# A change to a kernel

A Trainium2 kernel in raw Bass for eight cores. Each change is traced through the code before it is run; then its result is given, and at the end why.

## The inputs

From the reference program:

~~~python
D_MODEL = 1024
BATCH = 4
SEQ = 8192
DEPTH = 1
HEAD_DIM = 64
ATTN_HEADS = 8
KV_HEADS = 2
Q_PER_KV = ATTN_HEADS // KV_HEADS
WINDOW = 128
BLOCK = 128
ATTN_WIDTH = ATTN_HEADS * HEAD_DIM
KV_WIDTH = KV_HEADS * HEAD_DIM
POOL_WINDOWS = (2, 4, 8, 16)
POOL_GROUPS = len(POOL_WINDOWS)
POOL_WIDTH = D_MODEL - ATTN_WIDTH
POOL_GROUP_DIM = POOL_WIDTH // POOL_GROUPS
MIX_WIDTH = ATTN_WIDTH + POOL_WIDTH
IN_WIDTH = ATTN_WIDTH + 2 * KV_WIDTH + POOL_WIDTH
D_FF = ((8 * D_MODEL // 3 + 127) // 128) * 128
N_MOD = 9
ALPHA = (2.0 * DEPTH) ** 0.25
BETA = (8.0 * DEPTH) ** -0.25
LN_EPS = 1e-5
NEG_INF = -1e30
kernel_name = "hybrid_swa_sink_pool_macaron_deepnorm_adaln"
def setup_inputs(seed: int = 0) -> dict:
    key = jax.random.key(seed)
    ks = jax.random.split(key, 24)
    L, D, F = DEPTH, D_MODEL, D_FF
    nrm = lambda k, shape, s: jax.random.normal(k, shape, jnp.float32) * s
    col_scale = jnp.concatenate([
        jnp.ones((ATTN_WIDTH + KV_WIDTH,), jnp.float32),
        jnp.full((KV_WIDTH + POOL_WIDTH,), BETA, jnp.float32)])
    return {
        "x": nrm(ks[0], (BATCH, SEQ, D), 1.0),
        "c": nrm(ks[1], (BATCH, D), 1.0),
        "w_ada": nrm(ks[2], (L, D, N_MOD * D), 0.5 * D ** -0.5),
        "b_ada": nrm(ks[3], (L, N_MOD * D), 0.02),
        "ffn1_w_gate": nrm(ks[4], (L, D, F), D ** -0.5),
        "ffn1_w_up": nrm(ks[5], (L, D, F), BETA * D ** -0.5),
        "ffn1_w_down": nrm(ks[6], (L, F, D), BETA * F ** -0.5),
        "ln1_g": 1.0 + nrm(ks[7], (L, D), 0.02),
        "ln1_b": nrm(ks[8], (L, D), 0.02),
        "w_in": nrm(ks[9], (L, D, IN_WIDTH), D ** -0.5) * col_scale,
        "attn_sinks": nrm(ks[10], (L, ATTN_HEADS), 0.5),
        "pool_w_mix": nrm(ks[11], (L, POOL_GROUPS, POOL_GROUP_DIM, POOL_GROUP_DIM), POOL_GROUP_DIM ** -0.5),
        "pool_scale": 1.0 + nrm(ks[12], (L, POOL_WIDTH), 0.1),
        "w_out": nrm(ks[13], (L, MIX_WIDTH, D), BETA * MIX_WIDTH ** -0.5),
        "ln2_g": 1.0 + nrm(ks[14], (L, D), 0.02),
        "ln2_b": nrm(ks[15], (L, D), 0.02),
        "ffn2_w_gate": nrm(ks[16], (L, D, F), D ** -0.5),
        "ffn2_w_up": nrm(ks[17], (L, D, F), BETA * D ** -0.5),
        "ffn2_w_down": nrm(ks[18], (L, F, D), BETA * F ** -0.5),
        "ln3_g": 1.0 + nrm(ks[19], (L, D), 0.02),
        "ln3_b": nrm(ks[20], (L, D), 0.02),
    }
~~~

## The kernel

This version passes the check below. Parts that the changes do not touch are left out, as marked.

~~~python
import numpy as np
import ml_dtypes
from contextlib import ExitStack
import concourse.bass as bass
import concourse.mybir as mybir
from concourse.bass_utils import run_bass_kernel_spmd
F32 = mybir.dt.float32
BF16 = mybir.dt.bfloat16
U16 = mybir.dt.uint16
ALU = mybir.AluOpType
AF = mybir.ActivationFunctionType
AX = mybir.AxisListType
D = 1024
FF = 2816
NFC = 22
NGRP = 11
SEQ = 8192
TOK_OWN = 4096
NB_ALL = 33
TOK_IN = TOK_OWN + 128
ALPHA = 2.0 ** 0.25
LN_EPS = 1e-5
EPS_POST = LN_EPS / (ALPHA * ALPHA)
NEG = -1e30
POOL_WINDOWS = (2, 4, 8, 16)
ENG = ("pe", "act", "dve", "pool", "sp")
class Buf:
    def __init__(self, name, lo=None, hi=None):
        self.name = name
        self.lo, self.hi = lo, hi
        self.last_w = None
        self.readers = {}
        self.over = ()
        self.one = False
class Op:
    __slots__ = ("eng", "fn", "reads", "writes", "dur", "dma", "nbytes", "waits", "lag", "soft")
    def __init__(self, eng, fn, reads=(), writes=(), dur=0.1, dma=None, nbytes=0, waits=(), lag=0.0):
        self.lag = lag
        self.soft = 0.0
        self.eng, self.fn, self.dur, self.dma, self.nbytes, self.waits = eng, fn, dur, dma, nbytes, waits
        self.reads, self.writes = reads, writes
class Prog:
    def __init__(self, nc, es):
        self.nc, self.es = nc, es
        self.sems = {e: es.enter_context(nc.semaphore("s_" + e)) for e in ENG}
        self.cnt = {e: 0 for e in ENG}
        self.dcnt = {}
        self.q = {e: [] for e in ENG}
        self.waited = {e: {} for e in ENG}
        self.fin = {}
        self.free_at = {e: 0.0 for e in ENG}
        self.dma_at = {e: 0.0 for e in ENG}
        self.sw = []
        self.bufs = []
    def new_sem(self, name):
        self.sems[name] = self.es.enter_context(self.nc.semaphore(name))
        self.dcnt[name] = 0
        return name
    def buf(self, name, lo=None, hi=None):
        b = Buf(name, lo, hi)
        if lo is not None:
            b.over = [o for o in self.bufs if o.lo < hi and lo < o.hi]
            for o in b.over:
                o.over = list(o.over) + [b]
            self.bufs.append(b)
        return b
    def needs(self, op):
        need = {}
        def add(ev):
            if ev is not None and need.get(ev[0], 0) < ev[1]:
                need[ev[0]] = ev[1]
        for b in op.reads:
            add(b.last_w)
            if b.one:
                for kv in b.readers.items():
                    add(kv)
        for b in op.writes:
            add(b.last_w)
            for kv in b.readers.items():
                add(kv)
            for o in b.over:
                add(o.last_w)
                for kv in o.readers.items():
                    add(kv)
        for ev in op.waits:
            add(ev)
        return need
    def start(self, op):
        t = max(self.free_at[op.eng], op.soft)
        for ev in self.needs(op).items():
            if ev[0] == op.eng:
                continue
            f = self.fin[ev] + 0.1
            if op.lag and ev[0] not in ENG:
                f += op.lag
            if f > t:
                t = f
        return t
    def emit(self, op):
        t = self.start(op)
        eng = op.eng
        for b in op.reads:
            assert b.last_w is not None, b.name
        wl = []
        for k, v in self.needs(op).items():
            if k == eng and eng == "pe":
                continue
            if self.waited[eng].get(k, 0) >= v:
# ... lines 109 to 111 left out
        if op.dma is not None:
            self.dcnt[op.dma] += 16
            ev = (op.dma, self.dcnt[op.dma])
            if eng == "pool":
                if len(self.sw) >= 16:
                    t = max(t, self.sw[-16])
                self.free_at[eng] = t + 0.9
            else:
                self.free_at[eng] = t + 0.4
            t0 = max(self.dma_at[eng], t)
            busy = any(self.dma_at[o] > t0 for o in ENG if o != eng)
            self.dma_at[eng] = t0 + op.nbytes / (150e3 if busy else 285e3)
            self.fin[ev] = self.dma_at[eng] + 2.5
            if eng == "pool":
                self.sw.append(self.fin[ev])
        else:
            self.cnt[eng] += 1
            ev = (eng, self.cnt[eng])
            self.free_at[eng] = t + op.dur
            self.fin[ev] = t + op.dur + (0.2 if eng == "pe" else 0.05)
        self.q[eng].append((wl, op.fn, ev))
        for b in op.reads:
            if b.readers.get(ev[0], 0) < ev[1]:
                b.readers[ev[0]] = ev[1]
        for b in op.writes:
            b.last_w = ev
            b.readers = {}
        return ev
    def flush(self, block):
        qs, sems = self.q, self.sems
        def mk(eng):
            def body(e):
                for wl, fn, ev in qs[eng]:
                    for k, v in wl:
                        e.wait_ge(sems[k], v)
                    ins = fn(e)
                    ins.then_inc(sems[ev[0]], 1 if ev[0] in ENG else 16)
            return body
        block.tensor(mk("pe"))
        block.scalar(mk("act"))
        block.vector(mk("dve"))
        block.gpsimd(mk("pool"))
        block.sync(mk("sp"))
class Ring:
    gives = 0
    def __init__(self, items):
        self.free = list(items)
    def take(self):
        return self.free.pop(0) if self.free else None
    def give(self, x):
        self.free.append(x)
        Ring.gives += 1
class Sched:
    def __init__(self, P):
        self.P = P
        self.live = []
        self.flags = set()
        self.last = None
    def spawn(self, gen, prio):
        self.live.append([gen, None, prio])
        Ring.gives += 1
    def run(self):
        P = self.P
        while self.live:
            moved = True
            while moved:
                moved = False
                before = (len(self.flags), Ring.gives)
                for s in list(self.live):
                    if s[1] is None:
# ... lines 182 to 185 left out
                        except StopIteration:
                            self.live.remove(s)
                            moved = True
                moved = moved or before != (len(self.flags), Ring.gives)
            best = None
            for s in self.live:
                if s[1] is None or any(b.last_w is None for b in s[1].reads):
                    continue
                k = (round(P.start(s[1]), 2), s[2])
# ... lines 195 to 207 left out
def build_program():
    nc = bass.Bass("TRN2", target_bir_lowering=False)
    def din(name, shape, dt=F32):
        return nc.dram_tensor(name, list(shape), dt, kind="ExternalInput").ap()
# ... lines 212 to 229 left out
    out_c = nc.dram_tensor("out_c", [TOK_OWN, D], F32, kind="ExternalOutput").ap()
    scr_gu = nc.dram_tensor("scr_gu", [NGRP, 128, 8, 2, 256], BF16).ap()
    scr_d = nc.dram_tensor("scr_d", [2, 3, 128, 8, 512], BF16).ap()
    scr_win = nc.dram_tensor("scr_win", [128, 8, 1280], BF16).ap()
    scr_woa = nc.dram_tensor("scr_woa", [128, 4, D], BF16).ap()
    scr_wmo = nc.dram_tensor("scr_wmo", [128, 4, D], BF16).ap()
    scr_x1 = nc.dram_tensor("scr_x1", [TOK_IN, D], F32).ap()
    with ExitStack() as es:
        P = Prog(nc, es)
        S = Sched(P)
        flags = S.flags
        arena = es.enter_context(nc.sbuf_tensor("t_arena", [128, 207872 // 2], BF16))
        def view(lo, shape, dt=BF16):
            n = 1
            for s in shape:
                n *= s
            nb = n * (4 if dt == F32 else 2)
            ap = arena[:, lo // 2:(lo + nb) // 2]
            if dt != BF16:
                ap = ap.bitcast(dt)
            if len(shape) == 2:
                ap = ap.rearrange("p (a b) -> p a b", b=shape[1])
            elif len(shape) == 3:
                ap = ap.rearrange("p (a b c) -> p a b c", b=shape[1], c=shape[2])
            return ap
        class Tile:
            def __init__(self, name, lo, shape, dt=BF16):
                n = 1
                for s in shape:
                    n *= s
                self.ap = view(lo, shape, dt)
                self.buf = P.buf(name, lo, lo + n * (4 if dt == F32 else 2))
                self.name = name
                self.sem_name = None
                self.ring = None
            def sem(self):
                if self.sem_name is None:
                    self.sem_name = P.new_sem("d_" + self.name)
                return self.sem_name
        def sb(name, shape, dt=F32):
            return es.enter_context(nc.sbuf_tensor("t_" + name, list(shape), dt))
        G, W, A0, A1 = 0, 90112, 135168, 152064
        H0, H1, X0, N0, L0 = 168960, 175104, 181248, 193536, 199680
        ident = sb("ident_bf", [128, 128], BF16)
        masks = sb("masks", [128, 3, 128], BF16)
        negf = sb("negf", [128, 128])
        negsink = sb("negsink", [128, 8])
        sinkt = sb("sinkt", [128, 8])
        msc = sb("msc", [128, 6, 8])
        biasp = sb("biasp", [128, 72])
        pscale = sb("pscale", [128, 4])
        ct = sb("ct", [128, 8])
        csb = sb("csb", [128, 8], BF16)
        mhalf = sb("mhalf", [128, 4])
        NST = 8
        stt = sb("stt", [128, NST, 16])
        sgt = sb("sg", [128, 2, 384], BF16)
        att_s = sb("att_s", [128, 2, 4, 8])
        print("sbuf bytes remaining/partition:", nc.sbuf_bytes_remaining)
        B_const, B_cs, B_mh = P.buf("const"), P.buf("cs"), P.buf("mhalf")
        B_msc = [P.buf(f"msc{i}") for i in range(6)]
        B_sink = P.buf("sink")
        s_const, s_ct, B_ct = P.new_sem("d_const"), P.new_sem("d_ct"), P.buf("ct")
        ps = [es.enter_context(nc.psum_tensor(f"ps{i}", [128, 512], F32)) for i in range(8)]
        class Bank:
            def __init__(self, i):
                self.f = ps[i]
                self.h = ps[i][:].bitcast(BF16)
                self.buf = P.buf(f"ps{i}")
                self.buf.one = True
        banks = [Bank(i) for i in range(8)]
        FB = Ring(banks[0:4])
        XB = Ring(banks[4:8])
        def take(ring):
            while True:
                x = ring.take()
                if x is not None:
                    return x
                yield None
        def until(*keys):
            while not all(k in flags for k in keys):
                yield None
        st_ring = Ring([(stt[:, i, :], P.buf(f"st{i}")) for i in range(NST)])
        sg_ring = Ring([(sgt[:, i, :], P.buf(f"sg{i}")) for i in range(2)])
        xs1 = [Tile(f"xt{i}", X0 + i * 4096, [1024], F32) for i in range(3)]
        XR = Ring(xs1)
        NR = Ring([Tile(f"n2b{i}", N0 + i * 2048, [1024]) for i in range(3)])
        def dmaq(eng, out, in_, tile_sem, reads=(), writes=(), nbytes=0, waits=()):
            return Op(eng, lambda e: e.dma_start(out=out, in_=in_), reads, writes, 0.1, tile_sem, nbytes, waits)
        def mm_n(n):
            return max(n / 2400.0, 0.065)
        class HT:
            def __init__(self, name, lo):
                self.ap = view(lo, [8, 384])
                self.bufs = [P.buf(f"{name}_{k}", lo + k * 768, lo + (k + 1) * 768) for k in range(8)]
        class AT:
            def __init__(self, name, lo):
                self.ap = view(lo, [NFC, 384])
                self.bufs = [P.buf(f"{name}_{k}", lo + k * 768, lo + (k + 1) * 768) for k in range(NFC)]
        hTs = [HT("hT0", H0), HT("hT1", H1)]
        aTs = [AT("aT0", A0), AT("aT1", A1)]
        def ln_stats(src, B_src, eps):
            st, B_st = yield from take(st_ring)
            for h in range(2):
                yield Op("dve", lambda e, h=h: e.bn_stats(out=st[:, h * 6:h * 6 + 6], in_=src[:, h * 512:(h + 1) * 512]),
                         [B_src], [B_st], 0.69)
            yield Op("dve", lambda e: e.bn_aggr(out=st[:, 12:14], in_=st[:, 0:12]), [B_st], [B_st], 0.21)
            yield Op("dve", lambda e: e.tensor_scalar_add(out=st[:, 14:15], in0=st[:, 13:14], scalar1=eps), [B_st], [B_st], 0.15)
            yield Op("pool", lambda e: e.tensor_tensor(out=st[:, 14:15], in0=st[:, 14:15], in1=mhalf[:, 0:1], op=ALU.pow),
                     [B_st, B_mh], [B_st], 1.0)
            yield Op("dve", lambda e: e.tensor_scalar(out=st[:, 15:16], in0=st[:, 12:13], scalar1=st[:, 14:15], scalar2=-1.0,
                                                      op0=ALU.mult, op1=ALU.mult), [B_st], [B_st], 0.21)
            return st, B_st
        def act_affine(out, src, st, reads, writes, dur=1.24):
            return Op("act", lambda e: e.activation(out=out, in_=src, func=AF.Identity, scale=st[:, 14:15], bias=st[:, 15:16]),
                      reads, writes, dur)
        def mod_block(load, n2, key, keep=None):
            if keep is None:
                x = yield from take(XR)
                yield load(x)
            else:
                x = keep
            st, B_st = yield from ln_stats(x.ap, x.buf, LN_EPS)
            while not n2:
                yield None
            yield act_affine(n2[0].ap, x.ap, st, [x.buf, B_st], [n2[0].buf])
            st_ring.give((st, B_st))
            if keep is None:
                XR.give(x)
            flags.add(key)
        def hT_evac(bk, kcs, T, hT, mi, key, j, r):
            kc = kcs
            out, src = hT.ap[:, kc, 0:T], bk.h[:, j * 384:j * 384 + T]
            sc, bi = msc[:, 2 * mi + 1, kc:kc + 1], msc[:, 2 * mi, kc:kc + 1]
            rd = [bk.buf, B_msc[2 * mi], B_msc[2 * mi + 1]]
            if r % 2 == 0:
                yield Op("act", lambda e: e.activation(out=out, in_=src, func=AF.Identity, scale=sc, bias=bi), rd, [hT.bufs[kc]], 0.68)
            else:
                yield Op("dve", lambda e: e.tensor_scalar(out=out, in0=src, scalar1=sc, scalar2=bi, op0=ALU.mult, op1=ALU.add),
                         rd, [hT.bufs[kc]], 0.55)
            flags.add(key)
        def free_when(ring, item, *keys):
            yield from until(*keys)
            ring.give(item)
        def transposes(n2s, hT, mi, tag, prio):
            T = len(n2s) * 128
            for r in range(4):
                bk = yield from take(XB)
                def tr(e, r=r, bk=bk):
                    for j in range(2):
                        for b, n2 in enumerate(n2s):
                            ins = e.transpose(out=bk.h[:, j * 384 + b * 128:j * 384 + (b + 1) * 128],
                                              in_=n2.ap[:, (2 * r + j) * 128:(2 * r + j + 1) * 128], identity=ident[:])
                    return ins
                yield Op("pe", tr, [n2.buf for n2 in n2s] + [B_const], [bk.buf], 0.07 * 2 * len(n2s))
                for j in range(2):
                    S.spawn(hT_evac(bk, 2 * r + j, T, hT, mi, (tag, "ev", 2 * r + j), j, r), 0)
                S.spawn(free_when(XB, bk, (tag, "ev", 2 * r), (tag, "ev", 2 * r + 1)), 0)
            for n2 in n2s:
                NR.give(n2)
            yield from until(*[(tag, "ev", k) for k in range(8)])
            flags.add(tag + ("hT",))
        def load_block(dram, gb, rd=()):
            def mk(x):
                return dmaq("sp", x.ap, dram[gb * 128:(gb + 1) * 128, :], x.sem(), rd, [x.buf], 524288)
            return mk
        def take_n2(k, box):
            while len(NR.free) < k:
                yield None
            n2s = [NR.take() for _ in range(k)]
            for b, n2 in zip(box, n2s):
                b.append(n2)
            Ring.gives += 1
            return n2s
        def pre_ffn1(t, hT, gate=()):
            yield from until("mh", *gate)
            box = [[] for _ in range(3)]
            for i in range(3):
                S.spawn(mod_block(load_block(x_c, 3 * t + i), box[i], ("n1", t, i)), 2)
            n2s = yield from take_n2(3, box)
            yield from until(*[("n1", t, i) for i in range(3)])
            yield from transposes(n2s, hT, 0, ("t1", t), 2)
        wgu = [Tile(f"wgu{j}", G + j * 8192, [8, 2, 256]) for j in range(NGRP)]
        wd1 = [Tile(f"wd{k}", W + k * 2048, [1024]) for k in range(NFC)]
        def silu_evac(fc, bg, bu, aT, T, key):
            sg, B_sg = yield from take(sg_ring)
            yield Op("act", lambda e: e.activation(out=sg[:, 0:T], in_=bg.f[:, 0:T], func=AF.Silu), [bg.buf], [B_sg], 0.19 + T / 1200)
            FB.give(bg)
            yield Op("dve", lambda e: e.tensor_tensor(out=aT.ap[:, fc, 0:T], in0=bu.f[:, 0:T], in1=sg[:, 0:T], op=ALU.mult),
                     [bu.buf, B_sg], [aT.bufs[fc]], (T + 130) / 960)
            FB.give(bu)
            sg_ring.give((sg, B_sg))
            flags.add(key)
        def ffn_mm(bk, w, gu, s2, hT, T):
            def mm(e):
                for kc in range(8):
                    ins = e.matmul(bk.f[:, 0:T], lhsT=w.ap[:, kc, gu, s2 * 128:(s2 + 1) * 128], rhs=hT.ap[:, kc, 0:T],
                                   start=(kc == 0), stop=(kc == 7))
                return ins
            return Op("pe", mm, [w.buf] + hT.bufs, [bk.buf], 8 * mm_n(T))
        def gateup1(pairs, tag):
            for fc in range(NFC):
                w = wgu[fc // 2]
                for q, (hT, aT) in enumerate(pairs):
                    bg = yield from take(FB)
                    yield ffn_mm(bg, w, 0, fc % 2, hT, 384)
                    bu = yield from take(FB)
                    yield ffn_mm(bu, w, 1, fc % 2, hT, 384)
                    S.spawn(silu_evac(fc, bg, bu, aT, 384, (tag, "aT", q, fc)), 0)
                if fc % 2 == 1:
                    flags.add((tag, "slot", fc // 2))
            flags.add((tag, "gu"))
        def ln_tail(x, lnt, eps, key, store=None):
            st, B_st = yield from ln_stats(x.ap, x.buf, eps)
            yield act_affine(x.ap, x.ap, st, [x.buf, B_st], [x.buf])
            st_ring.give((st, B_st))
            yield Op("dve", lambda e: e.tensor_tensor(out=x.ap, in0=x.ap, in1=lnt[0].ap, op=ALU.mult), [x.buf, lnt[0].buf], [x.buf], 1.23)
            yield Op("pool", lambda e: e.tensor_tensor(out=x.ap, in0=x.ap, in1=lnt[1].ap, op=ALU.add), [x.buf, lnt[1].buf], [x.buf], 2.35)
            if store is not None:
                yield store(x)
                if key[0] == "out":
                    out_events.append(S.last)
                (x.ring or XR).give(x)
            flags.add(key)
        ln1 = [Tile("ln1g", L0, [1024], F32), Tile("ln1b", L0 + 4096, [1024], F32)]
        ln3 = [Tile("ln3g", L0, [1024], F32), Tile("ln3b", L0 + 4096, [1024], F32)]
        ln2 = [Tile("ln2g", G + 65536, [1024], F32), Tile("ln2b", G + 69632, [1024], F32)]
        XH = Ring([Tile("xh1", H1, [1024], F32)])
        for x in XH.free:
            x.ring = XH
        B_x1 = [P.buf(f"x1_{g}") for g in range(NB_ALL)]
        out_events = []
        def load_ln(lnt, i, gate=()):
            yield from until(*gate)
            for k, src in enumerate((lng_d[i], lnb_d[i])):
                yield dmaq("sp", lnt[k].ap, src.partition_broadcast(128), lnt[k].sem(), (), [lnt[k].buf], 524288)
        def add_evac(bk, x, h, key, ring=None):
            yield Op("dve", lambda e: e.tensor_tensor(out=x.ap[:, h * 512:(h + 1) * 512], in0=bk.f[:], in1=x.ap[:, h * 512:(h + 1) * 512],
                                                      op=ALU.add), [bk.buf, x.buf], [x.buf], 0.69)
            (ring or FB).give(bk)
            flags.add(key)
        def res_load(load, box, ring=None):
            x = yield from take(ring or XR)
            yield load(x)
            box.append(x)
        def after(gen, *keys):
            yield from until(*keys)
            yield from gen
        def down_first(aT):
            boxes = [[] for _ in range(3)]
            bks = []
            for i in range(6):
                ring = FB if i < 4 else XB
                bks.append(((yield from take(ring)), ring))
            for fc in range(NFC):
                if fc == NFC // 2:
                    for b in range(3):
                        S.spawn(res_load(load_block(x_c, b), boxes[b]), 2)
                def mm(e, fc=fc):
                    for b in range(3):
                        for h in range(2):
                            ins = e.matmul(bks[2 * b + h][0].f[:], lhsT=aT.ap[:, fc, b * 128:(b + 1) * 128],
                                           rhs=wd1[fc].ap[:, h * 512:(h + 1) * 512], start=(fc == 0), stop=(fc == NFC - 1))
                    return ins
                yield Op("pe", mm, [aT.bufs[fc], wd1[fc].buf], [b[0].buf for b in bks], 6 * mm_n(512))
            for b in range(3):
                while not boxes[b]:
# ... lines 497 to 499 left out
                def store(x, gb=b):
                    return dmaq("sp", scr_x1[gb * 128:(gb + 1) * 128, :], x.ap, x.sem(), [x.buf], [B_x1[gb]], 524288)
                S.spawn(after(ln_tail(boxes[b][0], ln1, EPS_POST, ("x1", b), store), ("ev1", 0, b, 0), ("ev1", 0, b, 1)), 1)
            flags.add(("S0", "down", 0))
        def down1(t, aT, tag):
            for b in range(3):
                gb = 3 * t + b
                box = []
                S.spawn(res_load(load_block(x_c, gb), box, XH if tag == "S9" and b == 1 else XR), 2)
                for h in range(2):
                    bk = yield from take(FB)
                    for part in range(2):
                        def mm(e, part=part, h=h, bk=bk, b=b):
                            for fc in range(part * 11, part * 11 + 11):
                                ins = e.matmul(bk.f[:], lhsT=aT.ap[:, fc, b * 128:(b + 1) * 128], rhs=wd1[fc].ap[:, h * 512:(h + 1) * 512],
                                               start=(fc == 0), stop=(fc == NFC - 1))
                            return ins
                        fcs = range(part * 11, part * 11 + 11)
                        yield Op("pe", mm, [aT.bufs[f] for f in fcs] + [wd1[f].buf for f in fcs], [bk.buf], 11 * mm_n(512))
                    while not box:
                        yield None
                    S.spawn(add_evac(bk, box[0], h, ("ev1", t, b, h)), 0)
                def store(x, gb=gb):
                    return dmaq("sp", scr_x1[gb * 128:(gb + 1) * 128, :], x.ap, x.sem(), [x.buf], [B_x1[gb]], 524288)
                S.spawn(after(ln_tail(box[0], ln1, EPS_POST, ("x1", gb), store), ("ev1", t, b, 0), ("ev1", t, b, 1)), 1)
            flags.add((tag, "down", t))
        def load_small():
            yield Op("dve", lambda e: e.memset(mhalf[:], -0.5), [], [B_mh], 0.1)
            flags.add("mh")
            yield dmaq("act", ct[:], c_c, s_ct, (), [B_ct], 4096)
            lst = [(biasp[:], b_ada), (ident[:], ident_d), (masks[:], masks_d), (negf[:], negf_d), (sinkt[:], sinks_d),
                   (pscale[:], pscale_d)]
            for i, (dst, src) in enumerate(lst):
                yield dmaq("act", dst, src, s_const, (), [], 4096)
            B_const.last_w = (s_const, P.dcnt[s_const])
            flags.add("small")
            yield Op("dve", lambda e: e.tensor_scalar_mul(out=negsink[:], in0=sinkt[:], scalar1=-1.0), [B_const], [B_sink], 0.1)
        def cs_gen():
            yield from until("small")
            yield Op("act", lambda e: e.activation(out=csb[:], in_=ct[:], func=AF.Silu), [B_ct], [B_cs], 1.5)
            flags.add("cs")
        ada0 = [Tile(f"ada0_{k}", A0 + k * 4096, [2, 1024]) for k in range(8)]
        def ada_first():
            bk = yield from take(FB)
            for i in range(8):
                t = ada0[i]
                yield dmaq("pool", t.ap, w_ada[i // 4][2 * (i % 4):2 * (i % 4) + 2].rearrange("k p n -> p k n"), t.sem(), (), [t.buf], 1048576)
            flags.add("ada0_loads")
            yield from until("cs")
            for i in range(8):
                def mm(e, i=i):
                    for k in range(2):
                        kc = 2 * (i % 4) + k
                        for d in range(8):
                            c = (i // 4) * 8 + d
                            ins = e.matmul(bk.f[:, c:c + 1], lhsT=ada0[i].ap[:, k, d * 128:(d + 1) * 128], rhs=csb[:, kc:kc + 1],
                                           start=(i == 0 and k == 0 and d == 0), stop=(i == 7 and k == 1 and d == 7), skip_group_check=True)
                    return ins
                yield Op("pe", mm, [ada0[i].buf, B_cs], [bk.buf], 16 * 0.04)
            for k in range(2):
                yield ada_out(bk, 8 * k, k, k)
            FB.give(bk)
            flags.add("ada0")
        def ada_out(bk, col, sec, slot):
            if slot % 2 == 0:
                return Op("dve", lambda e: e.tensor_tensor(out=msc[:, slot, :], in0=bk.f[:, col:col + 8], in1=biasp[:, sec * 8:sec * 8 + 8],
                                                           op=ALU.add), [bk.buf, B_const], [B_msc[slot]], 0.15)
            return Op("dve", lambda e: e.scalar_tensor_tensor(out=msc[:, slot, :], in0=bk.f[:, col:col + 8], scalar=1.0,
                                                              in1=biasp[:, sec * 8:sec * 8 + 8], op0=ALU.add, op1=ALU.add),
                      [bk.buf, B_const], [B_msc[slot]], 0.15)
        def ada_section(sec, stages, slot=None, gate=None, gate_tile=None, lag=15.0, loaded=False):
            bks = []
            for h in range(1 if gate is None else 2):
                bks.append((yield from take(XB)))
            bk = bks[0]
            n = len(stages)
            def ld(kc):
                t = stages[kc % n]
                return dmaq("pool", t.ap, w_ada[sec][kc], t.sem(), (), [t.buf], 524288)
            for kc in range(0 if loaded else min(n, 8)):
                yield ld(kc)
            for kc in range(8):
                t = stages[kc % n]
                def mm(e, kc=kc, t=t):
                    if gate is not None:
                        for h in range(2):
                            ins = e.matmul(bks[h].f[:], lhsT=csb[:, kc:kc + 1].to_broadcast([128, 128]), rhs=t.ap[:, h * 512:(h + 1) * 512],
                                           start=(kc == 0), stop=(kc == 7))
                        return ins
                    for d in range(8):
                        ins = e.matmul(bk.f[:, d:d + 1], lhsT=t.ap[:, d * 128:(d + 1) * 128], rhs=csb[:, kc:kc + 1],
                                       start=(kc == 0 and d == 0), stop=(kc == 7 and d == 7), skip_group_check=True)
                    return ins
                yield Op("pe", mm, [t.buf, B_cs], [b.buf for b in bks], 8 * 0.04 if gate is None else 0.43, lag=lag)
                if kc + n < 8:
                    yield ld(kc + n)
            if gate is None:
                yield ada_out(bk, 0, sec, slot)
                XB.give(bk)
                flags.add(("msc", slot))
            else:
                yield dmaq("sp", gate_tile.ap, b_ada_r[sec:sec + 1, :].partition_broadcast(128), gate_tile.sem(), (), [gate_tile.buf], 524288)
                for h in range(2):
                    hs = slice(h * 512, (h + 1) * 512)
                    yield Op("dve", lambda e, h=h, hs=hs: e.tensor_tensor(out=gate_tile.ap[:, hs], in0=bks[h].f[:], in1=gate_tile.ap[:, hs], op=ALU.add),
                             [bks[h].buf, gate_tile.buf], [gate_tile.buf], 0.69)
                    XB.give(bks[h])
                flags.add(("gate", gate))
        def fold_op(out, src, gt, scale, rd, wr, lag=10.0):
            return Op("dve", lambda e: e.scalar_tensor_tensor(out=out, in0=src, scalar=scale, in1=gt.ap, op0=ALU.mult, op1=ALU.mult),
                      rd, wr, 1.25, lag=lag)
        g1stage = [Tile(f"g1s{k}", W + 22528 + k * 2048, [1024]) for k in range(8)]
        gate1 = Tile("gate1", L0, [1024], F32)
        wst = [Tile(f"wst{i}", W + 24576 + i * 4096, [1024], F32) for i in range(5)] + [Tile("wst5", L0 + 4096, [1024], F32)]
        WST = (0, 1, 2, 3, 4, 0, 1, 2, 3, 4, 0, 1, 2, 1, 3, 2, 4, 3, 5, 4, -1, 5)
        def gu_load(j):
            return dmaq("pool", wgu[j].ap.rearrange("p k g n -> p k (g n)"), wgu_d[0][j].rearrange("k p n -> p k n"), wgu[j].sem(), (), [wgu[j].buf], 2097152)
        def load_gu1():
            yield from until("ada0_loads")
            for j in range(NGRP):
                if j == 7:
                    flags.add("gu1_some")
                    yield from until("g1loads")
                yield gu_load(j)
        def fold_wd1():
            yield from until("gu1_some", "cs")
            for kc in range(8):
                t = g1stage[kc]
                yield dmaq("pool", t.ap, w_ada[2][kc], t.sem(), (), [t.buf], 524288)
            flags.add("g1loads")
            yield from ada_section(2, g1stage, gate=0, gate_tile=gate1, lag=3.0, loaded=True)
            xs = None
            for k in range(NFC):
                x = wst[WST[k]] if WST[k] >= 0 else (yield from take(XR))
                if WST[k] < 0:
                    xs = x
# ... lines 636 to 641 left out
        def fold_one1(k, x):
            yield dmaq("sp", x.ap, wdn[0][k * 128:(k + 1) * 128, :], x.sem(), (), [x.buf], 524288)
            if k > 0:
                yield from until(("wd1", k - 1))
            yield fold_op(wd1[k].ap, x.ap, gate1, 0.5 / ALPHA, [x.buf, gate1.buf], [wd1[k].buf], 0.0)
            flags.add(("wd1", k))
# ... lines 648 to 658 left out
        def wmix_prep():
            yield dmaq("pool", wmixb.ap, wmix_d.rearrange("g c d -> c g d"), wmixb.sem(), (), [wmixb.buf], 262144)
            bk = yield from take(XB)
            def tr(e):
                for g in range(4):
                    ins = e.transpose(out=bk.h[:, g * 128:(g + 1) * 128], in_=wmixb.ap[:, g, :], identity=ident[:])
                return ins
            yield Op("pe", tr, [wmixb.buf, B_const], [bk.buf], 0.3)
            yield Op("act", lambda e: e.activation(out=wmixT.ap.rearrange("p g n -> p (g n)"), in_=bk.h[:, 0:512], func=AF.Copy),
                     [bk.buf], [wmixT.buf], 0.6)
            XB.give(bk)
        def fold_wout():
            for c in range(4):
                yield dmaq("sp", fst.ap, w_out[c], fst.sem(), (), [fst.buf], 524288)
                yield fold_op(fout.ap, fst.ap, gateb, 1.0 / ALPHA, [fst.buf, gateb.buf], [fout.buf])
                yield dmaq("sp", scr_woa[:, c, :], fout.ap, fout.sem(), [fout.buf], [], 262144)
                B_woa.last_w = S.last
            for g in range(4):
                yield dmaq("sp", fst.ap, w_out[4 + g], fst.sem(), (), [fst.buf], 524288)
                yield Op("dve", lambda e, g=g: e.tensor_scalar(out=fst.ap, in0=fst.ap, scalar1=pscale[:, g:g + 1], scalar2=1.0 / ALPHA,
                                                               op0=ALU.mult, op1=ALU.mult), [fst.buf, B_const], [fst.buf], 0.7, lag=10.0)
                yield fold_op(fout.ap, fst.ap, gateb, 1.0, [fst.buf, gateb.buf], [fout.buf])
                for h in range(2):
                    bk = yield from take(XB)
                    yield Op("pe", lambda e, g=g, h=h, bk=bk: e.matmul(bk.f[:], lhsT=wmixT.ap[:, g, :], rhs=fout.ap[:, h * 512:(h + 1) * 512],
                                                                       start=True, stop=True), [wmixT.buf, fout.buf], [bk.buf], 0.3, lag=4.0)
                    yield Op("act", lambda e, h=h, bk=bk: e.activation(out=wmoo.ap[:, h * 512:(h + 1) * 512], in_=bk.f[:], func=AF.Copy),
                             [bk.buf], [wmoo.buf], 0.6)
                    XB.give(bk)
                yield dmaq("sp", scr_wmo[:, g, :], wmoo.ap, wmoo.sem(), [wmoo.buf], [], 262144)
                B_wmo.last_w = S.last
            flags.add("wout")
        def bg_work():
# ... lines 692 to 704 left out
        def fold_wd2(ln):
            fs, fo = ((fst, fout), (fst2, fout2))[ln]
            for k in range(ln, NFC, 2):
                yield dmaq("sp", fs.ap, wdn[1][k * 128:(k + 1) * 128, :], fs.sem(), (), [fs.buf], 524288)
                yield fold_op(fo.ap, fs.ap, gateb, 0.25 / ALPHA, [fs.buf, gateb.buf], [fo.buf], 6.0)
                yield dmaq("sp", scr_d[:, k // 8, :, k % 8, :].rearrange("h p n -> p h n"), fo.ap.rearrange("p (h n) -> p h n", n=512),
                           fo.sem(), [fo.buf], [], 262144)
                d2_evs[ln] = S.last
            flags.add(f"wd2_{ln}")
        d2_evs = {}
        lanes = [(P.buf(f"lane{i}"), P.new_sem(f"d_lane{i}")) for i in range(2)]
        def casts():
            yield from until(("S0", "down", 1))
# ... lines 718 to 723 left out
            t0 = max(P.free_at.values())
            for i, (dst, src, nb, j) in enumerate(jobs):
                op = dmaq("pool", dst, src, lanes[i % 2][1], (), [], nb)
                op.soft = t0
                t0 += nb / 90e3
# ... lines 729 to 732 left out
        def p1_main():
            yield from until(("t1", 0, "hT"))
            yield from gateup1_gated([(hTs[0], aTs[0]), (hTs[1], aTs[1])], "S0", 0)
            S.spawn(pre_ffn1(2, hTs[0]), 2)
# ... lines 737 to 739 left out
            for t in range(2, 9):
                yield from until(("t1", t, "hT"))
                yield from gateup1([(hTs[0], aTs[0])], ("T", t))
                if t < 8:
                    S.spawn(pre_ffn1(t + 1, hTs[0]), 2)
                else:
                    S.spawn(pre_ffn1(9, hTs[0]), 2)
                    S.spawn(pre_ffn1(10, hTs[1], ("bg", ("t1", 9, "hT"))), 2)
                yield from until((("T", t), "aT", 0, 21))
                yield from down1(t, aTs[0], ("T", t))
            yield from until(("t1", 9, "hT"), ("t1", 10, "hT"), "bg")
            yield from gateup1([(hTs[0], aTs[0]), (hTs[1], aTs[1])], "S9")
            yield from until(("S9", "aT", 0, 21), ("S9", "aT", 1, 21))
# ... lines 753 to 755 left out
        def gateup1_gated(pairs, tag, _):
            for fc in range(NFC):
                w = wgu[fc // 2]
                for q, (hT, aT) in enumerate(pairs):
                    yield from until(("t1", q, "hT"))
                    bg = yield from take(FB)
                    yield ffn_mm(bg, w, 0, fc % 2, hT, 384)
                    bu = yield from take(FB)
                    yield ffn_mm(bu, w, 1, fc % 2, hT, 384)
                    S.spawn(silu_evac(fc, bg, bu, aT, 384, (tag, "aT", q, fc)), 0)
            flags.add((tag, "gu"))
# ... lines 767 to 799 left out
        m_tiles = [[3 * i + 1, 3 * i + 2, 3 * i + 3] for i in range(10)] + [[31, 32]]
        NT2 = len(m_tiles)
        WR = Ring(ring2[0:1])
        wq = []
        def p2_setup():
            yield from until(("S9", "slot", 2), "bg", "casts")
            evw = cast_evs[None]
            yield dmaq("sp", win.ap, scr_win, win.sem(), (), [win.buf], 2621440, tuple(evw))
            flags.add("mixw")
            yield from until(("S9", "slot", 9))
            for x in xs2[:2]:
                XR.give(x)
            yield from until(("proj", 0))
            yield dmaq("sp", woa.ap, scr_woa, woa.sem(), [B_woa], [woa.buf], 1048576)
            yield dmaq("sp", wmo.ap, scr_wmo, wmo.sem(), [B_wmo], [wmo.buf], 1048576)
            yield dmaq("sp", amat.ap, amat_d, amat.sem(), (), [amat.buf], 524288)
            flags.add("outw")
        def p2_mem():
            yield from until("p1")
            for w in ring2[1:]:
                WR.give(w)
            for x in xs2[2:]:
                XR.give(x)
            flags.add("p2mem")
        def stream2():
            yield from until(("S9", "gu"), "casts", "bg")
            for t in range(NT2):
                for j in range(NGRP):
                    w = yield from take(WR)
                    yield dmaq("sp", w.ap, scr_gu[j].rearrange("p a b c -> p (a b c)"), w.sem(), (), [w.buf], 1048576,
                               tuple(cast_evs[j]))
                    flags.add(("w2", t, j))
                    wq.append(w)
                for h in range(2):
                    for s in range(3):
                        n = 8 if s < 2 else 6
                        w = yield from take(WR)
                        yield dmaq("sp", w.ap[:, 0:n * 512], scr_d[h, s][:, 0:n, :].rearrange("p a b -> p (a b)"), w.sem(),
                                   [], [w.buf], n * 131072, tuple(d2_evs.values()))
                        wq.append(w)
        def next_w():
            while not wq:
                yield None
            return wq.pop(0)
        def m_pre(t, blocks, gate):
            yield from until(*gate)
            box = [[] for _ in blocks]
            for i, gb in enumerate(blocks):
                S.spawn(after(mod_block(load_block(scr_x1, gb, [B_x1[gb]]), box[i], ("n2", t, i)), ("x1", gb)), 2)
            n2s = yield from take_n2(len(blocks), box)
            yield from until(*[("n2", t, i) for i in range(len(blocks))])
            yield from until(("S9", "slot", 3))
            yield from transposes(n2s, hTm0 if t <= 0 else hTm1, 1, ("t2", t), 2)
        def x_evac(eng, bk, out, src, wr, key, dur):
            if eng == "act":
                yield Op("act", lambda e: e.activation(out=out, in_=src, func=AF.Copy), [bk.buf], wr, dur)
            else:
                yield Op("dve", lambda e: e.tensor_copy(out=out, in_=src), [bk.buf], wr, dur)
            XB.give(bk)
            flags.add(key)
        def m_proj(t, blocks, par, with_q):
            T = len(blocks) * 128
            hTm = hTm0 if t <= 0 else hTm1
            yield from until(("t2", t, "hT"), "mixw", ("S9", "slot", 5))
            if with_q:
                if t > 0:
                    yield from until(*[("qk", gb) for gb in m_tiles[t - 1]])
                for c in range(4):
                    bk = yield from take(XB)
                    def mm(e, c=c, bk=bk):
                        for kc in range(8):
                            ins = e.matmul(bk.f[:, 0:T], lhsT=win.ap[:, kc, c * 128:(c + 1) * 128], rhs=hTm.ap[:, kc, 0:T],
                                           start=(kc == 0), stop=(kc == 7))
                        return ins
                    yield Op("pe", mm, [win.buf] + hTm.bufs, [bk.buf], 8 * mm_n(T))
                    S.spawn(x_evac("act", bk, qT.ap[:, c, 0:T], bk.f[:, 0:T], [qT.buf], ("q", t, c), 0.5), 0)
            bk = yield from take(XB)
            def mmk(e):
                for kc in range(8):
                    ins = e.matmul(bk.f[:, 0:T], lhsT=win.ap[:, kc, 512:640], rhs=hTm.ap[:, kc, 0:T], start=(kc == 0), stop=(kc == 7))
                return ins
            yield Op("pe", mmk, [win.buf] + hTm.bufs, [bk.buf], 8 * mm_n(T))
            def k_evac(bk=bk):
                if with_q:
                    yield Op("act", lambda e: e.activation(out=kT[par].ap[:, 1:1 + len(blocks), :].rearrange("p a b -> p (a b)"), in_=bk.f[:, 0:T],
                                                           func=AF.Copy), [bk.buf], [kT[par].buf], 0.5)
                yield Op("dve", lambda e: e.tensor_copy(out=kT[1 - par].ap[:, 0, :], in_=bk.f[:, T - 128:T]), [bk.buf], [kTp[1 - par]], 0.3)
                XB.give(bk)
                flags.add(("k", t))
# ... lines 889 to 894 left out
                def mmv(e, b=b, b1=b1, b2=b2):
                    for kc in range(8):
                        for i, bb in enumerate((b1, b2)):
                            ins = e.matmul(bb.f[:, 0:320], lhsT=hTm.ap[:, kc, b * 128:(b + 1) * 128],
                                           rhs=win.ap[:, kc, 640 + i * 320:960 + i * 320], start=(kc == 0), stop=(kc == 7))
                    return ins
# ... lines 901 to 907 left out
        def att_block(t, b, gb, par):
# ... lines 909 to 911 left out
            E = yield from take(Et)
# ... lines 913 to 918 left out
                def mm(e, half=half, bks=bks):
                    for ci in range(2):
                        for kv in range(2):
                            ins = e.matmul(bks[kv].f[:, ci * 256:(ci + 1) * 256], lhsT=qT.ap[kv * 64:(kv + 1) * 64, 2 * half + ci, b * 128:(b + 1) * 128],
                                           rhs=kT[par].ap[kv * 64:(kv + 1) * 64, b:b + 2, :].rearrange("p a n -> p (a n)"), start=True, stop=True)
                    return ins
# ... lines 925 to 944 left out
                def ex(e, half=half, bks=bks):
                    for kv in range(2):
                        for ci in range(2):
                            h = kv * 4 + 2 * half + ci
                            ins = e.activation(out=E.ap[:, h, :], in_=bks[kv].f[:, ci * 256:ci * 256 + 128], func=AF.Exp, scale=0.125,
                                               bias=nm[:, h:h + 1], accum_out=Z[:, h:h + 1])
                    return ins
# ... lines 952 to 963 left out
            bk = yield from take(XB)
            def tr(e, bk=bk):
                for h in range(8):
                    ins = e.transpose(out=bk.h[:, h * 128:(h + 1) * 128], in_=Pn.ap[:, h, :], identity=ident[:])
                return ins
# ... lines 969 to 978 left out
            def pv(e, bk=bk):
                for i, (pt, vv) in enumerate(((PTc, vc), (PTp, vp))):
                    for kv in range(2):
                        ins = e.matmul(bk.f[kv * 64:(kv + 1) * 64, :], lhsT=vv.ap[:, kv * 64:(kv + 1) * 64],
                                       rhs=pt.ap[:, kv * 4:(kv + 1) * 4, :].rearrange("p h n -> p (h n)"), start=(i == 0), stop=(i == 1))
                return ins
# ... lines 985 to 991 left out
            def pl(e, bk=bk):
                for g in range(4):
                    e.matmul(bk.f[:, g * 128:(g + 1) * 128], lhsT=vp.ap[:, 128 + g * 128:256 + g * 128], rhs=amat.ap[:, a0 + g, :], start=True, stop=False)
                    ins = e.matmul(bk.f[:, g * 128:(g + 1) * 128], lhsT=vc.ap[:, 128 + g * 128:256 + g * 128], rhs=amat.ap[:, a0 + 4 + g, :],
                                   start=False, stop=True)
                return ins
# ... lines 998 to 1006 left out
                def mo(e, h=h, bk=bk):
                    for c in range(4):
                        e.matmul(bk.f[:], lhsT=at.ap[:, c, :], rhs=woa.ap[:, c, h * 512:(h + 1) * 512], start=(c == 0), stop=False)
                    for g in range(4):
                        ins = e.matmul(bk.f[:], lhsT=po.ap[:, g, :], rhs=wmo.ap[:, g, h * 512:(h + 1) * 512], start=False, stop=(g == 3))
                    return ins
                yield Op("pe", mo, [at.buf, po.buf, woa.buf, wmo.buf], [bk.buf], 8 * mm_n(512))
                def oe(h=h, bk=bk):
                    yield Op("dve", lambda e: e.tensor_tensor(out=x.ap[:, h * 512:(h + 1) * 512], in0=bk.f[:], in1=x.ap[:, h * 512:(h + 1) * 512],
                                                              op=ALU.add), [bk.buf, x.buf], [x.buf], 0.69)
                    XB.give(bk)
                    flags.add(("oe", gb, h))
# ... lines 1019 to 1024 left out
        def ln2_gen():
            yield from load_ln(ln2, 1, (("S9", "slot", 8),))
            flags.add("ln2")
        def ln3_gen():
            yield from until(*[("x1", gb) for gb in range(NB_ALL)])
            yield from load_ln(ln3, 2)
            flags.add("ln3")
        def c_pre(t, gate):
            yield from until(*gate)
            blocks = m_tiles[t]
            yield from until(*[("x2", gb) for gb in blocks])
            box = [[] for _ in blocks]
            for i, gb in enumerate(blocks):
                S.spawn(mod_block(None, box[i], ("n3", t, i), keep=x2[gb]), 1)
            n2s = yield from take_n2(len(blocks), box)
            yield from until(*[("n3", t, i) for i in range(len(blocks))])
            yield from transposes(n2s, hTc, 2, ("t3", t), 1)
        def tanh_evac(fc, bg, bu, T, key):
            th = yield from take(th_ring)
            yield Op("act", lambda e: e.activation(out=th.ap[:, 0:T], in_=bg.f[:, 0:T], func=AF.Tanh, scale=0.5), [bg.buf], [th.buf], 0.19 + T / 1200)
# ... lines 1045 to 1054 left out
        def c_main():
            yield from until("p2mem")
            S.spawn(c_pre(0, ()), 1)
            for t in range(NT2):
                blocks = m_tiles[t]
                nb = len(blocks)
                T = nb * 128
# ... lines 1062 to 1070 left out
                            def mm(e, bk=bk, gu=gu, s2=s2, wv=wv, T=T):
                                for kc in range(8):
                                    ins = e.matmul(bk.f[:, 0:T], lhsT=wv[:, kc, gu, s2 * 128:(s2 + 1) * 128], rhs=hTc.ap[:, kc, 0:T],
                                                   start=(kc == 0), stop=(kc == 7))
                                return ins
# ... lines 1076 to 1091 left out
                            def mm(e, s=s, n=n, bk=bk, b=b, wv=wvs[s]):
                                for i in range(n):
                                    fc = s * 8 + i
                                    ins = e.matmul(bk.f[:], lhsT=aT2.ap[:, fc, b * 128:(b + 1) * 128], rhs=wv[:, i, :], start=(fc == 0),
                                                   stop=(fc == NFC - 1))
                                return ins
# ... lines 1098 to 1102 left out
                            def store(x, gb=gb):
                                return dmaq("sp", out_c[(gb - 1) * 128:gb * 128, :], x.ap, x.sem(), [x.buf], [], 524288)
                            S.spawn(after(ln_tail(x2[gb], ln3, EPS_POST, ("out", gb), store), ("ev3", gb, 0), ("ev3", gb, 1)), 1)
        def m_main():
            yield from until("casts", ("msc", 2), ("msc", 3), ("t1", 10, "hT"))
            S.spawn(m_pre(-1, [0], ()), 2)
            yield from m_proj(-1, [0], 1, False)
            for t in range(NT2):
                S.spawn(m_pre(t, m_tiles[t], () if t == 0 else ([("x1", gb) for gb in range(27, NB_ALL)] if t == 1 else (("C", t - 2, 21),))), 2)
                yield from m_proj(t, m_tiles[t], t % 2, True)
                for b, gb in enumerate(m_tiles[t]):
                    S.spawn(att_block(t, b, gb, t % 2), 1)
# ... lines 1115 to 1127 left out
_NC_CACHE = {}
def _consts():
    ident = np.eye(128, dtype=np.float32)
# ... lines 1131 to 1150 left out
def gu_layout(g, u):
    v = np.stack([g.reshape(8, 128, NGRP, 256), u.reshape(8, 128, NGRP, 256)], axis=3)
    return np.ascontiguousarray(v.transpose(2, 0, 1, 3, 4)).reshape(NGRP, 8, 128, 512)
# ... lines 1154 to 1162 left out
    ident, masks, neg, a_gen, a_first = _consts()
    bf = ml_dtypes.bfloat16
# ... lines 1165 to 1206 left out
~~~

## The check

Each version is built for the chip and then run in the instruction-level simulator with its race detector on. The run must end, and the outputs must be finite and agree with the reference within bounds. A version can fail by a data race, a semaphore race, a deadlock, NaN or inf, wrong values, a read of memory that it has not written, or a refusal by the build. The simulator fills memory that was never written with NaN and refuses most reads of bytes that still belong to an earlier tile. The race detector takes semaphore waits and drains, with what follows from them, as order. Queue order serves between TensorE's matmuls and transposes, except in the row-tile case below; on another engine it does not order a compute instruction's write after an earlier compute instruction's read, whatever the distance. It also counts as data races, when nothing orders them, two engines on one PSUM bank and 32-partition quadrant, reads included; two matmuls from different row tiles of one tiling mode into one bank and quadrant; and two Pool instructions in which different Q7 cores both read or both write the same 16 partitions, the cores being counted from each operand's start partition. A wait on an engine's compute instruction covers its earlier compute instructions. Most reads of SBUF or PSUM bytes last written under another tensor's name are refused, padding included.

## Change 1, to the kernel above

~~~diff
--- before.py
+++ after.py
@@ -322,6 +322,7 @@
             def __init__(self, name, lo):
                 self.ap = view(lo, [8, 384])
                 self.bufs = [P.buf(f"{name}_{k}", lo + k * 768, lo + (k + 1) * 768) for k in range(8)]
+                self.sem = P.new_sem("d_" + name)
         class AT:
             def __init__(self, name, lo):
                 self.ap = view(lo, [NFC, 384])
@@ -371,7 +372,7 @@
         def free_when(ring, item, *keys):
             yield from until(*keys)
             ring.give(item)
-        def transposes(n2s, hT, mi, tag, prio):
+        def pe_transposes(n2s, hT, mi, tag, prio):
             T = len(n2s) * 128
             for r in range(4):
                 bk = yield from take(XB)
@@ -388,6 +389,30 @@
             for n2 in n2s:
                 NR.give(n2)
             yield from until(*[(tag, "ev", k) for k in range(8)])
+            flags.add(tag + ("hT",))
+        PE_TR = (("t1", 0), ("t1", 1), ("t2", -1), ("t2", 0), ("t3", 0))
+        def modulate(T, hT, mi, kc):
+            v = hT.ap[:, kc, 0:T]
+            sc, bi = msc[:, 2 * mi + 1, kc:kc + 1], msc[:, 2 * mi, kc:kc + 1]
+            return Op("dve", lambda e: e.tensor_scalar(out=v, in0=v, scalar1=sc, scalar2=bi, op0=ALU.mult, op1=ALU.add),
+                      [hT.bufs[kc], B_msc[2 * mi], B_msc[2 * mi + 1]], [hT.bufs[kc]], 0.25)
+        def transposes(n2s, hT, mi, tag, prio):
+            T = len(n2s) * 128
+            if tag in PE_TR:
+                yield from pe_transposes(n2s, hT, mi, tag, prio)
+                return
+            for i, n2 in enumerate(n2s):
+                op = Op("act", lambda e, i=i, n2=n2: e.dma_start_transpose(out=hT.ap[:, :, i * 128:(i + 1) * 128], in_=n2.ap),
+                        [n2.buf], hT.bufs if i == 0 else [], 0.1, hT.sem, 262144)
+                yield op
+            ev = (hT.sem, P.dcnt[hT.sem])
+            for bf in hT.bufs:
+                bf.last_w = ev
+            for n2 in n2s:
+                n2.buf.readers[hT.sem] = ev[1]
+                NR.give(n2)
+            for kc in range(8):
+                yield modulate(T, hT, mi, kc)
             flags.add(tag + ("hT",))
         def load_block(dram, gb, rd=()):
             def mk(x):
~~~

### Trace

1. The diff, hunk by hunk.
- Hunk 1: each `HT` gains `self.sem = P.new_sem("d_" + name)`, one DMA semaphore per `HT` object built (hT0, hT1, and any built in the left-out lines for hTm0, hTm1, hTc).
- Hunk 2: the old `transposes` becomes `pe_transposes`, body unchanged (XB banks, `ident`, `hT_evac`).
- Hunk 3: adds `PE_TR`, `modulate` (in-place DVE `tensor_scalar` on `hT.ap[:, kc, 0:T]`, scalars from `msc`) and a new `transposes`. For tags outside `PE_TR` it issues one `dma_start_transpose` per n2 tile from ACT into `hT.ap[:, :, i*128:(i+1)*128]`, counts on `hT.sem`, patches `last_w` and `readers` by hand, and returns the n2 tiles to NR.

2. Left out and bearing on this change: emit lines 109 to 111, run lines 182 to 185 and 195 to 207, and the definitions of hTm0, hTm1, hTc; they are not guessed at.

3. Which calls take the new path? t1 with t = 2..10 (hTs[0] for 2..9, hTs[1] for 10), t2 with t = 1..10 (hTm1), t3 with t = 1..10 (hTc). That gives 29 calls. Tile 10 of `m_tiles` is `[31, 32]`, so T = 256 there; elsewhere T = 384. At most five new semaphores join a few dozen tile semaphores.

4. Is the DMA legal? The Trainium skill, page "DMA: Bandwidth & Descriptors", requires for a crossbar transpose an SP or ACT issuer, an SBUF destination, a 2-byte dtype, a partition count that is a multiple of 16, and 32-byte alignment. The issuer is ACT. Source and destination are bf16 views of `arena`, so there is no cast. The source is [128, 1024] at N0 = 193536 = 6048·32, step 2048. The destination starts at H0 = 168960 = 5280·32 or H1 = 175104 = 5472·32, with 768 bytes per kc and 256 per i, all multiples of 32. Each listed condition holds. The new `modulate` has bf16 SBUF in and out over the same bytes, with two fp32 pointer scalars of one dtype, all from partition 0. It is legal.

5. Layout. The old path put `n2[tok, kc*128 + p]` at `hT[p, kc, b*128 + tok]`. The new out is [128, 8, 128] and the input [128, 1024], 131072 elements each. Splitting the input's 1024 columns as (kc, p) gives the old layout. How a three-dimensional destination is folded against a two-dimensional source, the Trainium skill does not say; this stays an open risk of refusal or permuted values.

6. Semaphore counts for hT0. Call t1,2 brings d_hT0 to 16, 32, 48; t1,3 to 64, 80, 96; the last t1 call on it, t1,9, to 384. Three DMAs share the semaphore in flight. Could a wait sit on a partial count that different increments meet? DMA 0's emit sets `last_w = (sem, 16)`, but `bf.last_w = ev` lifts it to 48 once the generator resumes after DMA 2. `modulate` is yielded later and waits on 48. n2[0] holds `readers[sem] = 16` only until `n2.buf.readers[hT.sem] = ev[1]`, which runs before `NR.give(n2)`, so its next writer waits on 48. No other generator touches these hT bufs before the flag `tag + ("hT",)`. Every wait is on a full total.

7. Can the next call's increments overtake those waits? DMA 0 of call t1,3 writes `hT.bufs`; `needs` adds `last_w` (the DVE modulate events) and the PE readers. Those modulates waited for 48, so ACT issues the increments 49..96 only after 48 was complete. A later wait on 48 by ACT for an n2 tile finds a count whose first 48 came from the first call. The suspicion closes on `add(b.last_w)` for `op.writes`.

8. DMAs 1 and 2 declare no writes. Are they ordered after earlier readers of hT? They write columns 128..255 and 256..383 of the same eight bufs. Waits are executed as `e.wait_ge(sems[k], v)` on ACT's sequencer before `fn(e)`, so DMA 0's waits on PE, on DVE and on overlapping buffers in `b.over` (xh1 at H1) block the sequencer before DMAs 1 and 2 are issued. The order follows from the wait, not from completion order. The three destinations are disjoint, so no write-write conflict arises among them.

9. Source ready? n2 is written by `act_affine` on ACT, and the DMA that reads it is also issued on ACT. The skip `if k == eng and eng == "pe"` spares only PE, so the DMA carries a wait on s_act up to that activation's count. The read follows the write's completion.

10. Readers of the result. `ffn_mm` and `m_proj` read `hT.bufs`, whose `last_w` is now the DVE event of `modulate` for each kc, and start only after `("t1", t, "hT")` and `("t2", t, "hT")` respectively. `modulate` covers 0:T, exactly the columns the DMAs wrote; for T = 256 the matmuls read `0:T` as well. All bytes are under the one name `t_arena`, so no read crosses tensor names. `B_msc[2*mi]` and `B_msc[2*mi+1]` are read as in `hT_evac`. Neighbouring modulates on DVE touch different kc blocks.

11. A late writer of H1. In "S9", `XH` loads xh1 over hT1's first 4096 bytes; through `b.over` it waits on hT1's `last_w` (DVE) and its PE readers, which follow the 48 of d_hT1. Ordered.

12. Concurrent transposes. The same DMA page warns that two transposing streams in flight corrupt each other, a stream being those from SP, those from ACT, or GpSimd gathers. Every transpose here comes from ACT, one stream, even when hTm1 and hTc calls overlap. The printed code has no remote writes.

13. Deadlock? ACT blocks at DMA 0 on PE and DVE events. `emit` only waits on events already emitted, in one global order, so no cycle forms. XB banks are no longer taken on this path, which only frees the ring; the old waits on bank buffers leave with the banks.

14. Values. Before, the scale and shift acted on bf16 transposed data in PSUM and rounded once to bf16. Now they act on the same bf16 values in SBUF and round once. The results agree.

15. Weighing. No ordering fault follows from the printed lines. The riskiest new access is the undeclared write of DMAs 1 and 2 with the shared `hT.sem`; it is closed by DMA 0's waits on the same sequencer and by `bf.last_w = ev` on the full count. The residual risk is the SBUF-to-SBUF transpose into a three-dimensional destination of step 5. The forecast is a pass.

Verdict before the run: it passes the check (chance of passing: 62 in 100).

### Result

The version passed the check.

## Why change 1 passed

A near version failed with a semaphore race:

~~~text
SemaphoreRace: Activation (I-15127) waits for semaphore $107 d_hT0 >= 16, which can be met by SP (I-25317) (incremented it to 16) and also by SP (I-25324) (incremented it to 48): on hardware the wait may pass after either.
~~~

From that version to this one (the hunks that bear on the fault; one other is left out):

~~~diff
--- before.py
+++ after.py
@@ -366,11 +399,17 @@
         def transposes(n2s, hT, mi, tag, prio):
             T = len(n2s) * 128
+            if tag in PE_TR:
+                yield from pe_transposes(n2s, hT, mi, tag, prio)
+                return
             for i, n2 in enumerate(n2s):
-                op = Op("sp", lambda e, i=i, n2=n2: e.dma_start_transpose(out=hT.ap[:, :, i * 128:(i + 1) * 128], in_=n2.ap),
+                op = Op("act", lambda e, i=i, n2=n2: e.dma_start_transpose(out=hT.ap[:, :, i * 128:(i + 1) * 128], in_=n2.ap),
                         [n2.buf], hT.bufs if i == 0 else [], 0.1, hT.sem, 262144)
                 yield op
+            ev = (hT.sem, P.dcnt[hT.sem])
+            for bf in hT.bufs:
+                bf.last_w = ev
+            for n2 in n2s:
+                n2.buf.readers[hT.sem] = ev[1]
                 NR.give(n2)
-            for bf in hT.bufs:
-                bf.last_w = (hT.sem, P.dcnt[hT.sem])
             for kc in range(8):
                 yield modulate(T, hT, mi, kc)
~~~

The weak point is `hT.sem`: up to three transposing DMAs are in flight on it, so only a call's full total (48 for the first call on d_hT0) means all have landed. `emit` records `b.readers[ev[0]] = ev[1]`, which leaves the first n2 tile with reader count 16 and the second with 32.

The near version ran `NR.give(n2)` inside the loop, right after each `yield op`, with those partial counts standing. The next `act_affine` into the first tile, an Activation instruction, likely became I-15127, which waits for "d_hT0 >= 16". The message names the increments to 16 (I-25317) and to 48 (I-25324) as both able to meet it. The Trainium skill, page "DMA: Bandwidth & Descriptors", gives the rule: with DMAs in flight on one semaphore, a later DMA's completions can fill an earlier count.

This version executes `n2.buf.readers[hT.sem] = ev[1]` before `NR.give(n2)`, after the last DMA is emitted, and `bf.last_w = ev` before `modulate`. Every wait then names the full total. The next call's first DMA waits on the `modulate` events through `add(b.last_w)`, so its increments follow that total. The move from "sp" to "act" is likely not the cure; that move alone is not run.

The trace in hindsight. Step 6 decided it: it quoted `n2.buf.readers[hT.sem] = ev[1]` ahead of `NR.give(n2)`, the spot where the near version failed; the counts 48, 96 and 384 recount correctly. Step 7 closed the overtaking by the next call. The pass settles step 5's doubt for the build and the simulator: the three-dimensional destination is accepted and gives the old layout; the chip is not run. Steps 1 and 3 assumed hTm1 and hTc are `HT` objects, and steps 8 and 9 relied on emit's wait list; these rest partly on left-out lines. Step 4 checked alignment only for destinations at H0 and H1, while 20 of the 29 calls write hTm1 or hTc, whose addresses are not printed.

To carry over. When several DMAs that no wait orders can be in flight on one semaphore at a wait, check every recorded wait value, including the reader entry on each source tile: it must be their full total, set before the tile returns to its ring.
